# A change to a kernel

A Trainium2 kernel in raw Bass. Each change is traced through the code before it is run; then its result is given, and at the end why.

## The inputs

From the reference program:

~~~python
D_MODEL = 1024
BATCH = 1
SEQ = 256
DEPTH = 2
DEC_BATCH = 8
DEC_SEQ = 16
PAST_LEN = 128
CHUNK = 64
Q_BLOCK = 128
EPS = 1e-6
N_MOD = 6
POOL_GROUPS = 4
POOL_GDIM = 64
POOL_WIDTH = POOL_GROUPS * POOL_GDIM
POOL_WINDOWS = (2, 4, 8, 16)
POOL_HIST = max(POOL_WINDOWS) - 1
GMLP_GROUPS = 4
GMLP_GDIM = 64
GMLP_WIDTH = GMLP_GROUPS * GMLP_GDIM
GMLP_CHUNK = 128
ATT_HEADS = 4
ATT_QK_DIM = 64
ATT_V_DIM = 128
ATT_QK_WIDTH = ATT_HEADS * 2 * ATT_QK_DIM
ATT_WIDTH = ATT_HEADS * ATT_V_DIM
MIX_WIDTH = POOL_WIDTH + GMLP_WIDTH + ATT_WIDTH
IN_WIDTH = POOL_WIDTH + 2 * GMLP_WIDTH + 2 * ATT_QK_WIDTH + ATT_WIDTH
SPLIT_POINTS = (POOL_WIDTH, POOL_WIDTH + GMLP_WIDTH, POOL_WIDTH + 2 * GMLP_WIDTH,
                POOL_WIDTH + 2 * GMLP_WIDTH + ATT_QK_WIDTH,
                POOL_WIDTH + 2 * GMLP_WIDTH + 2 * ATT_QK_WIDTH)
REL_BUCKETS = 32
REL_MAX_DIST = 128
PEER_HEADS = 8
PEER_NKEYS = 128
PEER_EXPERTS = PEER_NKEYS * PEER_NKEYS
PEER_HALF = 128
PEER_TOPK = 16
def setup_inputs(seed: int = 0) -> dict:
    key = jax.random.key(seed)
    ks = jax.random.split(key, 32)
    f32 = jnp.float32
    D = D_MODEL
    def nrm(k, shape, s):
        return jax.random.normal(k, shape, f32) * s
    return {
        'x_prompt': nrm(ks[0], (BATCH, SEQ, D), 1.0),
        'x_sample': nrm(ks[1], (DEC_BATCH, DEC_SEQ, D), 1.0),
        'c_prompt': nrm(ks[2], (BATCH, D), 1.0),
        'c_sample': nrm(ks[3], (DEC_BATCH, D), 1.0),
        'cache_k': nrm(ks[4], (DEPTH, DEC_BATCH, PAST_LEN, ATT_HEADS, 2 * ATT_QK_DIM), 1.0),
        'cache_v': nrm(ks[5], (DEPTH, DEC_BATCH, PAST_LEN, ATT_HEADS, ATT_V_DIM), 1.0),
        'state_pool': nrm(ks[6], (DEPTH, DEC_BATCH, POOL_HIST, POOL_WIDTH), 1.0),
        'rel_bias': nrm(ks[7], (REL_BUCKETS, ATT_HEADS), 0.2),
        'w_ada': nrm(ks[8], (DEPTH, D, N_MOD * D), 0.5 * D ** -0.5),
        'b_ada': nrm(ks[9], (DEPTH, N_MOD * D), 0.02),
        'g_norm': 1.0 + nrm(ks[10], (DEPTH, 2, D), 0.05),
        'w_in': nrm(ks[11], (DEPTH, D, IN_WIDTH), D ** -0.5),
        'w_out': nrm(ks[12], (DEPTH, MIX_WIDTH, D), MIX_WIDTH ** -0.5),
        'w_pool': nrm(ks[13], (DEPTH, POOL_GROUPS, POOL_GDIM, POOL_GDIM), POOL_GDIM ** -0.5),
        's_pool': 1.0 + nrm(ks[14], (DEPTH, POOL_WIDTH), 0.1),
        'g_gv': 1.0 + nrm(ks[15], (DEPTH, GMLP_WIDTH), 0.05),
        'w_s': nrm(ks[16], (DEPTH, GMLP_GROUPS, GMLP_CHUNK, GMLP_CHUNK), GMLP_CHUNK ** -0.5),
        'b_s': 1.0 + nrm(ks[17], (DEPTH, GMLP_GROUPS, GMLP_CHUNK), 0.1),
        'g_qk': 1.0 + nrm(ks[18], (DEPTH, 2, ATT_QK_DIM), 0.05),
        'lam_vecs': nrm(ks[19], (DEPTH, 4, ATT_QK_DIM), 0.1),
        'g_sub': 1.0 + nrm(ks[20], (DEPTH, ATT_WIDTH), 0.05),
        'w_pq': nrm(ks[21], (DEPTH, D, PEER_HEADS * PEER_QDIM), D ** -0.5),
        'sub_keys': nrm(ks[22], (DEPTH, PEER_HEADS, 2, PEER_NKEYS, PEER_HALF), PEER_HALF ** -0.5),
        'u_tab': nrm(ks[23], (DEPTH, PEER_EXPERTS, D), D ** -0.5),
        'v_tab': nrm(ks[24], (DEPTH, PEER_EXPERTS, D), PEER_HEADS ** -0.5),
    }
def setup_inputs(seed=0):
    import zlib
    import numpy as np
    out = dict(_drawn_inputs(seed))
    spreads = {}
    factors = {'s_pool': 2.756, 'lam_vecs': 5.106, 'g_sub': 4.292, 'b_s': 3.014}
    for name, (base, spread) in spreads.items():
        noise = np.random.default_rng([zlib.crc32(name.encode()), seed]).standard_normal(out[name].shape)
        drawn = base * np.exp(spread * noise) if base else spread * noise
        out[name] = __import__('jax').numpy.asarray(drawn.astype(out[name].dtype))
    for name, factor in factors.items():
        out[name] = (out[name] * factor).astype(out[name].dtype)
    return out
~~~

## The kernel

This version passes the check below. Parts that the changes do not touch are left out, as marked.

~~~python
import math
from contextlib import ExitStack
import numpy as np
import concourse.bass as bass
from concourse import mybir
F32 = mybir.dt.float32
R32 = mybir.dt.float32r
BF16 = mybir.dt.bfloat16
U32 = mybir.dt.uint32
ALU = mybir.AluOpType
ACT = mybir.ActivationFunctionType
AX = mybir.AxisListType
DEPTH, D, P = 2, 1024, 128
SEQ, NB, NS, PAST = 256, 8, 16, 128
T = SEQ + NB * NS
TT = T // P
KD = D // P
EPS = 1e-6
HIST = 15
SEG = HIST + NS
LINE = HIST + SEQ + NB * SEG
NMOD = 6
C9 = 1 + NB
H = 4
# ... lines 25 to 27 left out
NK = 256
PH, TOPK, NKEY = 8, 16, 128
# ... lines 30 to 32 left out
DIST = 512
C_ID, C_ONE, C_BLK, C_MP, C_MS, C_IOTA, C_F128, C_F16, C_SEL, C_CNT = 0, 128, 256, 384, 512, 640, 768, 896, 1024, 1033
# ... lines 35 to 50 stand in the diff
                                        (14, True), (16, False), (15, True), (17, False), (16, True), (17, True)]
Z_AFTER = {u: n + 1 for n, u in enumerate(ZU)}
ZN = len(ZU)
# ... lines 54 to 63 stand in the diff
        here = [(nc.sbuf_base + 63) // 64 * 64]
        def at(name, shape, off, dt=F32):
            return nc.alloc_sbuf_tensor_at(name, [P] + shape, dt, offset=off)
        def own(name, shape, dt=F32):
            size = int(np.prod(shape)) * (2 if dt == BF16 else 4)
            t = at(name, shape, here[0], dt)
            here[0] += (size + 31) // 32 * 32
            return t
        def both(name, shape, off):
            return at(name, shape, off), at(name + "_lo", shape, off, R32)
        cst = own("cst", [C_N])
        par = [own(f"par{l}", [Q_N]) for l in range(DEPTH)]
        xT = own("xT", [KD, T])
        HH = here[0]
        hh = own("hh", [KD, T], R32)
        HT = here[0]
        hT = own("hT", [KD, T])
        hl = at("hl", [KD, T], HT, R32)
        mods = [own(f"mods{l}", [NMOD * KD, C9]) for l in range(DEPTH)]
        IT = here[0]
        iT = own("iT", [T])
# ... lines 85 to 91 stand in the diff
        A0 = here[0]
        B0 = A0 + 65536 + TT * H * NK * 4
        win_a, win_b = both("win_a", [KD, V_AT], A0), both("win_b", [KD, IN_W - V_AT], A0 + KD * V_AT * 4)
        ckT = at("ckT", [H, NB, PAST], A0)
        cv = at("cv", [NB, H * P], A0 + 16384)
        bias = at("bias", [TT, H, NK], A0 + 32768)
# ... lines 98 to 104 stand in the diff
        tb = at("tb", [PH, TOPK], r0 + 1024, U32)
        taf = at("taf", [PH, TOPK], r0 + 1536, BF16)
        tbf = at("tbf", [PH, TOPK], r0 + 2048, BF16)
        tv = at("tv", [PH, TOPK], r0 + 2560)
# ... lines 109 to 136 left out
        wsT = at("wsT", [2, H, P], W1 + 22528)
# ... lines 138 to 159 stand in the diff
        oneh = at("oneh", [DIST], HT)
# ... lines 161 to 163 left out
        bias0 = at("bias0", [TT, H, NK], HT)
# ... lines 165 to 172 stand in the diff
            return [sem(f"{name}{s}") for s in range(n)]
        ld_const, ld_x, ld_small, ld_attn, ld_wout, ld_bias, st_line, st_bias, st_out = (
# ... lines 175 to 186 stand in the diff
            sem(n) for n in ("sq_done", "ss_pe", "ms_done", "rt_done", "h_done", "x_done"))
        z_pe, z_ev, hist_zero, qpad_zero = sem("z_pe"), sem("z_ev"), sem("hist_zero"), sem("qpad_zero")
        qksq, qkss, qkms, qkrt, qk_done = (sem(n) for n in ("qksq", "qkss", "qkms", "qkrt", "qk_done"))
        pool_d, pool_pe, pool_ev = sem("pool_d"), sem("pool_pe"), sem("pool_ev")
        ws_done, vms_done, vrt_done, vn_done, gm_pe, gm_done = (
            sem(n) for n in ("ws_done", "vms_done", "vrt_done", "vn_done", "gm_pe", "gm_done"))
        lamdot, lamexp, qpad_done = sem("lamdot"), sem("lamexp"), sem("qpad_done")
        lg_pe, mx_done, exp_done, a_done, tr_pe, tr_ev, pv_pe = (
            sem(n) for n in ("lg_pe", "mx_done", "exp_done", "a_done", "tr_pe", "tr_ev", "pv_pe"))
# ... lines 196 to 207 stand in the diff
            def step(ins, s):
                ins.then_inc(s, 1)
# ... lines 210 to 217 stand in the diff
            return win_a[lo][:, :, c:c + w] if c < V_AT else win_b[lo][:, :, c - V_AT:c - V_AT + w]
        @block.sync
        def _(sp):
            for dst, src in ((cT, a["cT"]), (cst, a["cst"]), (par[0], a["par"][0]), (par[1], a["par"][1])):
                sp.dma_start(dst[:], src).then_inc(ld_const, 16)
# ... lines 223 to 230 left out
            def load_win(l, n):
                c = slice(WIN_AT[n], WIN_AT[n] + WIN_W)
                sp.dma_start(win_part(0, WIN_AT[n], WIN_W), a["win"][l, :, :, c]).then_inc(ld_win[min(n // 2, 2)], 16)
            for n in range(len(WIN_AT)):
                load_win(0, n)
            for l in range(DEPTH):
                L = l + 1
                if l == 0:
# ... lines 239 to 245 stand in the diff
                    sp.dma_start(line8[c][:, :, 0:HIST], a["spT"][l, :, c]).then_inc(ld_small, 16)
                sp.wait_ge(z_ev, ZN * l + Z_AFTER[Z_GV - 1, False])
                for c in range(2):
                    sp.dma_start(o["pool_p"][l, c], zaE[:, c, SEQ:SEQ + HIST]).then_inc(st_mix, 16)
                    sp.dma_start(o["pool_s"][l, c], line8[c][:, :, NS:SEG]).then_inc(st_mix, 16)
# ... lines 251 to 260 left out
                for t in range(TT):
                    sp.dma_start(o["v_out"][l, t], vtok[:, t, :]).then_inc(st_out, 16)
                sp.wait_ge(qk_done, 2 * L)
                sp.dma_start(o["k_out"][l], qkT[:, H:2 * H, :]).then_inc(st_out, 16)
                sp.wait_ge(pv_pe, TT * L)
                sp.wait_ge(mx_done, TT * L)
                sp.dma_start(wpq[0][0][:], a["wpq"][l, 0]).then_inc(ld_wpq[0], 16)
# ... lines 268 to 300 stand in the diff
            sp.wait_ge(st_out, 16 * (DEPTH * 4 + 1))
# ... lines 302 to 308 stand in the diff
                L = l + 1
# ... lines 310 to 316 stand in the diff
                        g.wait_ge(h_hi, KD * n + k + 1)
                        sub(hl[:, k], hT[:, k], hh[:, k].bitcast(F32), ALU.subtract).then_inc(h_lo, 1)
                def low(n, raw, lo, hi):
                    g.wait_ge(w_hi, WG * l + n + 1)
                    sub(lo, raw, hi.bitcast(F32), ALU.subtract).then_inc(w_lo, 1)
# ... lines 322 to 331 left out
                for n in range(2 * PH):
                    raw, lo = wpq[n // PH]
                    c = slice(n % PH * P, (n % PH + 1) * P)
# ... lines 335 to 356 stand in the diff
            act.dma_start(line_d, line[0:H, :]).then_inc(st_line, 16)
            act.wait_ge(st_line, 16)
            act.wait_ge(bias_init, 2)
            def toeplitz(q0, nq, t, k0, nk, first):
                src = bass.AP(line_d.tensor, DIST // 2 + first - (nq - 1), [[1, nq], [DIST, H], [1, nk]])
# ... lines 362 to 386 left out
            for l in range(DEPTH):
# ... lines 388 to 393 left out
                def high_in(n):
                    part = (0, 1, 2)[min(n // 4, 2)]
# ... lines 396 to 519 left out
                for u in range(2 * PH):
# ... lines 521 to 523 left out
                    copy(q2[u % 2][:], ps[:, u % 2, 0:T]).then_inc(q2_ev, 1)
                    if u + 2 < 2 * PH:
                        high_pq(u + 2)
# ... lines 527 to 635 stand in the diff
            chain = dve_chain
            tt, ts, stt, red = nc.vector.tensor_tensor, nc.vector.tensor_scalar, nc.vector.scalar_tensor_tensor, nc.vector.tensor_reduce
# ... lines 638 to 686 left out
            def residual(k, src, m, gate):
                stt(xT[:, k, 0:SEQ], src[:, 0:SEQ], m[:, gate + k, 0:1], xT[:, k, 0:SEQ], ALU.mult, ALU.add)
                gs = m[:, gate + k, 1:C9].unsqueeze(2).broadcast_to([P, NB, NS])
                step(tt(resid[:].rearrange("p (b s) -> p b s", b=NB), src[:, SEQ:T].rearrange("p (b s) -> p b s", b=NB), gs, ALU.mult), chain)
                step(tt(xT[:, k, SEQ:T], xT[:, k, SEQ:T], resid[:], ALU.add), x_done)
            for l in range(DEPTH):
# ... lines 693 to 786 left out
                for o_ in range(2):
                    dst = qpad[:].rearrange("p h (c o) q -> p h c o q", o=2)[:, :, :, o_, NS * o_:NS * o_ + NS]
# ... lines 789 to 808 left out
                iota = cst[:, C_IOTA:C_IOTA + NKEY]
                step(nc.vector.tensor_copy(iob[:], iota[:, 0:TOPK]), chain)
                for u in range(2 * PH):
                    dve.wait_ge(sc_ev, 2 * PH * l + u + 1)
                    for part in range(2):
# ... lines 814 to 820 left out
                        if part == 0:
# ... lines 822 to 828 stand in the diff
                    c0 = halves[:, :, 0, :].unsqueeze(3).broadcast_to([P, PH, TOPK, TOPK])
                    c1 = halves[:, :, 1, :].unsqueeze(2).broadcast_to([P, PH, TOPK, TOPK])
# ... lines 831 to 843 stand in the diff
                            step(ins, chain)
                    step(nc.vector.tensor_copy(st[:, 144:152], tv[:, :, 0]), chain)
                    step(tt(tv[:], tv[:], st[:, 144:152].unsqueeze(2).broadcast_to([P, PH, TOPK]), ALU.subtract), tvs_done)
# ... lines 847 to 851 left out
# ... lines 852 to 904 stand in the diff
            idn = cst[:, C_ID:C_ID + P]
            ones = cst[:, C_ONE:C_ONE + P]
# ... lines 907 to 917 left out
            for n in range(DEPTH * NMOD):
# ... lines 919 to 933 left out
                if n == FLIP:
                    pe.wait_ge(ld_bias, 16 * (2 + 2 * NB))
                    pe.wait_ge(line_ev, 1)
                    for m in range(2 * TT):
# ... lines 938 to 940 left out
                        src = brev[:, m // 2, m % 2 * 2:m % 2 * 2 + 2, :].rearrange("p h k -> p (h k)")
# ... lines 942 to 948 left out
            for l in range(DEPTH):
# ... lines 950 to 1121 left out
                for u in range(2 * PH):
# ... lines 1123 to 1125 left out
                    split_chunks(ps[:, u % 2, 0:T], WG * l + W_PQ + u, uhi[u % 2], wpq[u // PH][1][:, :, c], None if u else h_ready).then_inc(q2_pe, 1)
                    if u:
# ... lines 1128 to 1194 stand in the diff
    large = np.minimum(15, 8 + np.floor(2 * np.log2(np.maximum(n, 8) / 8) + 1e-9).astype(int))
# ... lines 1196 to 1217 left out
def kernel(x_prompt, x_sample, c_prompt, c_sample, cache_k, cache_v, state_pool, rel_bias, w_ada, b_ada,
# ... lines 1219 to 1222 left out
    A = np.asarray
    con = np.ascontiguousarray
# ... lines 1225 to 1235 left out
        np.repeat(A(b_s).reshape(DEPTH, 2, 2, P), 64, axis=2).transpose(0, 2, 1, 3).reshape(DEPTH, P, 2 * P),
# ... lines 1237 to 1241 left out
    given = {
# ... lines 1243 to 1253 left out
        "wsT": con(np.stack([ws, wss], axis=2)),
        "spT": con(A(state_pool).reshape(DEPTH, NB, HIST, 2, P).transpose(0, 4, 3, 1, 2)),
# ... lines 1256 to 1263 stand in the diff
        "v_out": (DEPTH, TT, P, H * P),
# ... lines 1265 to 1270 left out
    ins = {n: nc.dram_tensor(f"in_{n}", v.shape, F32, kind="ExternalInput").ap() for n, v in given.items()}
# ... lines 1272 to 1285 left out
~~~

## The check

Each version is built for the chip and then run in the instruction-level simulator with its race detector on. The run must end, and the outputs must be finite and agree with the reference within bounds. A version can fail by a data race, a semaphore race, a deadlock, NaN or inf, wrong values, a read of memory that it has not written, or a refusal by the build. The simulator fills memory that was never written with NaN and refuses most reads of bytes that still belong to an earlier tile.

## Change 1, to the kernel above

~~~diff
--- before.py
+++ after.py
@@ -35,16 +35,11 @@
 C_N = C_CNT + 2 * LINE
 Q_BADA, Q_GN, Q_SP, Q_GQK, Q_GSUB, Q_BS, Q_GGV, Q_LAM = 0, 48, 64, 66, 68, 72, 328, 584
 Q_N = Q_LAM + 256
-UR = 4
-PAIR = 2
-NTILE = NKEY
-PRE = 24
-POST = 8
-GT = 64
-NG = T // GT
-TPG = (NTILE - PRE - POST) // NG
-GP = 3
-TOK = 4
+NU = 8
+NV = 8
+QUAD = 32
+NBATCH = P // 4
+LAG = 16
 ZG = [768 + P * n for n in range(8)] + [P * n for n in (0, 1, 4, 5, 2, 3)] + [V_AT + P * n for n in range(4)]
 Z_GV, Z_U, Z_V = 10, 12, 14
 ZU = [(g, False) for g in range(12)] + [(10, True), (12, False), (11, True), (13, False), (14, False), (15, False),
@@ -54,10 +49,8 @@
 WG = len(ZG) + KD + 2 * PH
 WIN_W = 256
 WIN_AT = tuple(range(768, V_AT, WIN_W)) + tuple(range(0, 768, WIN_W)) + tuple(range(V_AT, IN_W, WIN_W))
-PIECES = TPG // UR
 FLIP = 7
 U_VMS, U_POOL, U_GM, U_LG = 16, 18, 20, 22
-SOFT = (1, 2, 4, 6)
 def build(nc, a, o):
     ctx = ExitStack()
     with ctx:
@@ -85,7 +78,7 @@
         jT = own("jT", [T])
         gT = own("gT", [T])
         lam = own("lam", [4 + 128])
-        zero = own("zero", [T], BF16)
+        idr = own("idr", [P], R32)
         st = own("st", [160])
         resid = own("resid", [NB * NS])
         iob = own("iob", [TOPK], BF16)
@@ -98,7 +91,6 @@
         wout, wout_lo = both("wout", [KD, D], A0 + 45056)
         skT = at("skT", [2 * PH, NKEY], A0 + 32768)
         wpq = [both("wpq0", [KD, D], A0), both("wpq1", [KD, D], A0 + 40960)]
-        gst = [at(f"gst{s}", [NKEY, GT], A0 + s * 32768) for s in range(2)]
         r0 = A0 + 65536
         ti = at("ti", [PH, TOPK], r0, U32)
         ta = at("ta", [PH, TOPK], r0 + 512, U32)
@@ -138,22 +130,20 @@
         wpl = at("wpl", [2, 64], W1 + 26624)
         assert W1 + 27136 <= nc.sbuf_usable_end, (W1 + 27136, nc.sbuf_usable_end)
         sc = at("sc", [TT, 2 * PH, NKEY], B0)
-        pick = [at(f"pick{t}", [3, P], B0 + t * 8192) for t in range(TT)]
+        pick = [at(f"pick{t}", [3, P], B0 + t * 1536) for t in range(TT)]
+        eU = [at(f"eU{t}", [P], B0 + 4608 + t * 512, U32) for t in range(TT)]
+        eV = [at(f"eV{t}", [P], B0 + 6144 + t * 512, U32) for t in range(TT)]
+        eF = at("eF", [P], B0 + 7680)
+        adot = [at(f"adot{t}", [P], B0 + 8192 + t * 512) for t in range(TT)]
+        wtok = [at(f"wtok{t}", [P], B0 + 9728 + t * 512) for t in range(TT)]
+        ysb = at("ysb", [D], B0 + 11264)
         cand = at("cand", [PH, TOPK, TOPK], B0 + 24576)
-        oh = [at(f"oh{s}", [TOK, 1 + GP, P], B0 + 24576 + s * 4096, BF16) for s in range(2)]
-        gP = [at(f"gP{n}", [T], B0 + 32768 + n * 1536) for n in range(GP)]
-        gR = at("gR", [T], B0 + 32768 + GP * 1536, BF16)
         eq = at("eq", [PH, TOPK, TOPK], B0 + 32768, BF16)
         q2 = [at(f"q2_{s}", [T], B0 + 40960 + s * 1536) for s in range(2)]
-        aout = [at(f"aout{s}", [PAIR, T], B0 + 40960 + s * 3072) for s in range(2)]
-        uring = [both(f"uring{s}", [KD, P], B0 + 47104 + s * 4096) for s in range(UR)]
         uhi = [at(f"uhi{s}", [KD, P], B0 + 63488 + s * 4096, R32) for s in range(2)]
-        vring = [both(f"vring{s}", [D], B0 + s * 4096) for s in range(UR)]
-        vhi = [at(f"vhi{s}", [D], B0 + 63488 + s * 4096, R32) for s in range(2)]
-        gin = [at(f"gin{s}", [NG, PAIR, GT], B0 + 16384 + s * 3072) for s in range(2)]
-        ain = [at(f"ain{s}", [PAIR, T], B0 + 31744 + s * 3072) for s in range(2)]
-        wv = [both(f"wv{s}", [PAIR, T], B0 + 25600 + s * 3072) for s in range(2)]
-        wvhi = [at(f"wvhi{s}", [PAIR, T], B0 + (22528, 37888)[s], R32) for s in range(2)]
+        uring = [at(f"uring{s}", [D], A0 + s * 4096) for s in range(NU)]
+        Wd = [at(f"Wd{s}", [P, QUAD], A0 + 32768 + s * 16384) for s in range(2)]
+        vring = [at(f"vring{s}", [D], B0 + 36864 + s * 4096) for s in range(NV)]
         wada = [at(f"wada{s}", [KD, D], B0 + s * KD * D * 4) for s in range(2)]
         mpart = [at(f"mpart{s}", [512], B0 + 65536 + s * 2048) for s in range(2)]
         cT = at("cT", [KD, 32], B0 + 69632)
@@ -165,8 +155,6 @@
         ps = ctx.enter_context(nc.psum_tensor("ps", [P, 8, 512], F32))
         line_d = nc.dram_tensor("bias_line", (H, DIST), F32, kind="Internal").ap()
         bias_d = nc.dram_tensor("bias_scratch", (P, TT, H, NK), F32, kind="Internal").ap()
-        act_d = nc.dram_tensor("act_scratch", (NTILE, P, T), F32, kind="Internal").ap()
-        gate_d = nc.dram_tensor("gate_scratch", (NG, P, NTILE, GT), F32, kind="Internal").ap()
         def sem(name):
             return ctx.enter_context(nc.semaphore(name))
         def sems(name, n):
@@ -175,12 +163,11 @@
             sem(n) for n in ("ld_const", "ld_x", "ld_small", "ld_attn", "ld_wout", "ld_bias", "st_line", "st_bias", "st_out"))
         ld_mask, ld_keys, st_mix = sem("ld_mask"), sem("ld_keys"), sem("st_mix")
         ld_ada, ld_win, ld_wpq = sems("ld_ada", 2), sems("ld_win", 3), sems("ld_wpq", 2)
-        ld_u, ld_v, ld_ag = sems("ld_u", UR), sems("ld_v", UR), sems("ld_ag", 2)
-        st_a, st_g = sems("st_a", 2), sems("st_g", 2)
+        ld_u, ld_v = sems("ld_u", NU), sems("ld_v", NV)
         silu_done, adm_pe, adm_ev, ada_used, ada_tr, mods_done = (
             sem(n) for n in ("silu_done", "adm_pe", "adm_ev", "ada_used", "ada_tr", "mods_done"))
-        flip_pe, flip_ev, line_pe, line_ev, bias_init, bias_done, zero_done = (
-            sem(n) for n in ("flip_pe", "flip_ev", "line_pe", "line_ev", "bias_init", "bias_done", "zero_done"))
+        flip_pe, flip_ev, line_pe, line_ev, bias_init, bias_done, idr_done = (
+            sem(n) for n in ("flip_pe", "flip_ev", "line_pe", "line_ev", "bias_init", "bias_done", "idr_done"))
         dve_chain = sem("dve_chain")
         w_hi, w_lo, w_used, h_hi, h_lo, y_hi, y_lo = (sem(n) for n in ("w_hi", "w_lo", "w_used", "h_hi", "h_lo", "y_hi", "y_lo"))
         sq_done, ss_pe, ms_done, rt_done, h_done, x_done = (
@@ -196,12 +183,10 @@
         apad_zero, past_pe, past_ev = sem("apad_zero"), sem("past_pe"), sem("past_ev")
         osq, oss, oms, ort, o_done, wo_pe = (sem(n) for n in ("osq", "oss", "oms", "ort", "o_done", "wo_pe"))
         q2_pe, q2_ev, sc_pe, sc_ev = sem("q2_pe"), sem("q2_ev"), sem("sc_pe"), sem("sc_ev")
-        tvs_done, texp_done, pick_done, pick_pe, pick_ev = (
-            sem(n) for n in ("tvs_done", "texp_done", "pick_done", "pick_pe", "pick_ev"))
-        u_hi, u_lo, u_used, u_pe, gelu_done = (sem(n) for n in ("u_hi", "u_lo", "u_used", "u_pe", "gelu_done"))
-        oh_done, g_pe, g_ev = sem("oh_done"), sem("g_pe"), sem("g_ev")
-        v_hi, v_lo, v_used, v_pe, vall_pe = (sem(n) for n in ("v_hi", "v_lo", "v_used", "v_pe", "vall_pe"))
-        wmul, wv_hi, wv_lo = sem("wmul"), sem("wv_hi"), sem("wv_lo")
+        tvs_done, texp_done, eu_done, ef_pe, ev_done = (sem(n) for n in ("tvs_done", "texp_done", "eu_done", "ef_pe", "ev_done"))
+        htok_pe, u_dot, gelu_done, w_done, w_pe, wd_zero, wd_done = (
+            sem(n) for n in ("htok_pe", "u_dot", "gelu_done", "w_done", "w_pe", "wd_zero", "wd_done"))
+        v_pe, y_ev, y_pe, y_add = sem("v_pe"), sem("y_ev"), sem("y_pe"), sem("y_add")
         block = ctx.enter_context(nc.Block())
         def counted(eng):
             count = {}
@@ -210,8 +195,6 @@
                 count[s.name] = count.get(s.name, 0) + 1
                 eng.wait_ge(s, count[s.name])
             return step
-        NPAIR = NTILE // PAIR
-        QUADS = T // TOK
         W_OUT, W_PQ = len(ZG), len(ZG) + KD
         line8 = [zaE[:, c, HIST + SEQ:LINE].rearrange("p (b s) -> p b s", b=NB) for c in range(2)]
         def win_part(lo, c, w):
@@ -239,7 +222,9 @@
                     sp.wait_ge(ada_tr, 2 * DEPTH * NMOD)
                     sp.wait_ge(mods_done, 2 * DEPTH)
                 else:
-                    sp.wait_ge(vall_pe, l)
+                    sp.wait_ge(v_pe, TT * NBATCH * l)
+                    for n in range(len(WIN_AT)):
+                        load_win(l, n)
                 sp.dma_start(wsT[:], a["wsT"][l]).then_inc(ld_small, 16)
                 sp.dma_start(wpl[:], a["wpool"][l]).then_inc(ld_small, 16)
                 for c in range(2):
@@ -268,33 +253,6 @@
                 sp.dma_start(skT[:], a["skT"][l]).then_inc(ld_keys, 16)
                 sp.wait_ge(wo_pe, KD * L)
                 sp.dma_start(wpq[1][0][:], a["wpq"][l, 1]).then_inc(ld_wpq[1], 16)
-                ub = NTILE * l
-                def load_u(e, s):
-                    sp.dma_start(uring[s][0][:], a["uT"][l, bass.ds(e, 1)].rearrange("i d k j -> d (i k) j")).then_inc(ld_u[s], 16)
-                sp.wait_ge(st_mix, 16 * 5 * L)
-                sp.wait_ge(st_out, 16 * 4 * L)
-                sp.wait_ge(h_done, 2 * KD * L)
-                for s in range(UR):
-                    load_u(s, s)
-                with sp.Fori(0, NTILE // UR - 1) as i:
-                    for s in range(UR):
-                        sp.wait_ge(u_pe, UR * i + (s + ub + 1))
-                        load_u(UR * i + (s + UR), s)
-                def load_v(e, s):
-                    sp.dma_start(vring[s][0][:], a["vt"][l, bass.ds(e, 1)].rearrange("i j d -> j (i d)")).then_inc(ld_v[s], 16)
-                sp.wait_ge(pick_pe, TT * L)
-                for s in range(UR):
-                    load_v(s, s)
-                for s in range(2):
-                    sp.wait_ge(st_g[s], 16 * PIECES * (NG // 2) * L)
-                cut = [3 * n for n in range(len(WIN_AT) + 1)] + [NTILE // UR - 1] if l + 1 < DEPTH else [0, NTILE // UR - 1]
-                for n, (lo, hi) in enumerate(zip(cut, cut[1:])):
-                    with sp.Fori(lo, hi) as i:
-                        for s in range(UR):
-                            sp.wait_ge(v_pe, UR * i + (s + ub + 1))
-                            load_v(UR * i + (s + UR), s)
-                    if l + 1 < DEPTH and n < len(WIN_AT):
-                        load_win(l + 1, n)
             sp.wait_ge(x_done, 2 * KD * DEPTH)
             sp.dma_start(o["y"], xT[:]).then_inc(st_out, 16)
             sp.wait_ge(st_mix, 16 * 5 * DEPTH)
@@ -302,7 +260,6 @@
         @block.gpsimd
         def _(g):
             sub = nc.gpsimd.tensor_tensor
-            g.memset(zero[:], 0.0).then_inc(zero_done, 1)
             g.memset(brev[:, 0, :, P:NK], NEG).then_inc(bias_init, 1)
             g.memset(brev[:, 2, :, P:NK], NEG).then_inc(bias_init, 1)
             for l in range(DEPTH):
@@ -310,7 +267,7 @@
                 if l == 0:
                     g.wait_ge(ada_tr, 2 * DEPTH * NMOD)
                 else:
-                    g.wait_ge(vall_pe, l)
+                    g.wait_ge(v_pe, TT * NBATCH * l)
                 g.memset(zaE[:, :, 0:HIST], 0.0).then_inc(hist_zero, 1)
                 def low_h(n):
                     for k in range(KD):
@@ -335,22 +292,43 @@
                     if n == 2:
                         low_h(2 * l + 1)
                     low(W_PQ + n, raw[:, :, c], lo[:, :, c], uhi[n % 2][:])
-                ub = NTILE * l
-                with g.Fori(0, NTILE // UR) as i:
-                    for s in range(UR):
-                        g.wait_ge(u_hi, UR * i + (s + ub + 1))
-                        sub(uring[s][1][:], uring[s][0][:], uhi[s % 2][:].bitcast(F32), ALU.subtract).then_inc(u_lo, 1)
-                with g.Fori(0, NTILE // UR) as i:
-                    for s in range(UR):
-                        g.wait_ge(v_hi, UR * i + (s + ub + 1))
-                        sub(vring[s][1][:], vring[s][0][:], vhi[s % 2][:].bitcast(F32), ALU.subtract).then_inc(v_lo, 1)
+                def gather_u(t, k):
+                    n = (TT * l + t) * P + k
+                    if n >= NU:
+                        g.wait_ge(u_dot, n - NU + 1)
+                    g.indirect_dma_start(uring[n % NU][:], None, a["u"], bass.IndirectOffsetOnAxis(ap=eU[t][:, k:k + 1], axis=0)).then_inc(ld_u[n % NU], 16)
+                def gather_v(t, m):
+                    n = (TT * l + t) * P + m
+                    if n >= NV:
+                        g.wait_ge(v_pe, n // 4 - NV // 4 + 1)
+                    tok = QUAD * (m % 4) + m // 4
+                    g.indirect_dma_start(vring[n % NV][:], None, a["v"], bass.IndirectOffsetOnAxis(ap=eV[t][:, tok:tok + 1], axis=0)).then_inc(ld_v[n % NV], 16)
+                g.wait_ge(sc_ev, 2 * PH * L)
+                g.wait_ge(eu_done, TT * l + 1)
+                for k in range(P):
+                    gather_u(0, k)
+                    if k == NU - 1:
+                        for s in range(2):
+                            g.memset(Wd[s][:], 0.0).then_inc(wd_zero, 1)
+                for t in range(1, TT):
+                    g.wait_ge(eu_done, TT * l + t + 1)
+                    g.wait_ge(ev_done, TT * l + t)
+                    for k in range(P):
+                        gather_u(t, k)
+                        if k >= LAG:
+                            gather_v(t - 1, k - LAG)
+                    for m in range(P - LAG, P):
+                        gather_v(t - 1, m)
+                g.wait_ge(ev_done, TT * L)
+                for m in range(P):
+                    gather_v(TT - 1, m)
         @block.scalar
         def _(act):
             step = counted(act)
             def copy(dst, src, **k):
                 return act.activation(dst, src, ACT.Copy, **k)
-            act.sem_inc(g_ev, 2)
             act.wait_ge(ld_const, 16 * 6)
+            copy(idr[:], cst[:, C_ID:C_ID + P]).then_inc(idr_done, 1)
             act.activation(cT[:], cT[:], ACT.Silu).then_inc(silu_done, 1)
             act.wait_ge(line_pe, 1)
             step(copy(line[0:H, :], ps[0:H, 7, :]), line_ev)
@@ -527,109 +505,42 @@
                     if u:
                         scores_out(u - 1)
                 scores_out(2 * PH - 1)
-                ub, pb, gb = NTILE * l, NPAIR * l, QUADS * l
-                def high_u(i, s):
-                    act.wait_ge(ld_u[s % UR], 16 * i + (16 * (s // UR) + 16 * (NTILE // UR) * l + 16))
-                    if isinstance(i, int) and UR * i + s < 2:
-                        act.wait_ge(w_used, WG * L)
-                        act.wait_ge(w_lo, WG * L)
-                    else:
-                        act.wait_ge(u_used, UR * i + (s + ub - 1))
-                        act.wait_ge(u_lo, UR * i + (s + ub - 1))
-                    copy(uhi[s % 2][:], uring[s % UR][0][:]).then_inc(u_hi, 1)
-                def gelu(i, s, first=False):
-                    act.wait_ge(u_pe, UR * i + (s + ub + 1))
-                    if s % 2 == 0 and not first:
-                        act.wait_ge(st_a[s // 2], 16 * i + 16 * (NPAIR // 2) * l)
-                    act.activation(aout[s // 2][:, s % 2, :], ps[:, s % 2, 0:T], ACT.Gelu).then_inc(gelu_done, 1)
-                    if s % 2:
-                        act.wait_ge(gelu_done, UR * i + (s + ub + 1))
-                        dst = act_d[bass.ds(UR * i + (s - 1), PAIR)].rearrange("i j t -> j i t")
-                        act.dma_start(dst, aout[s // 2][:]).then_inc(st_a[s // 2], 16)
                 def softmax(t):
                     act.wait_ge(tvs_done, TT * l + t + 1)
                     act.activation(tv[:], tv[:], ACT.Exp).then_inc(texp_done, 1)
-                high_u(0, 0)
-                high_u(0, 1)
-                for s in range(UR):
-                    high_u(0, s + 2)
-                    gelu(0, s, l == 0)
-                for t in range(TT):
-                    with act.Fori(SOFT[t], SOFT[t + 1]) as i:
-                        for s in range(UR):
-                            high_u(i, s + 2)
-                            gelu(i, s)
-                    softmax(t)
-                for t in range(TT):
-                    act.wait_ge(pick_pe, TT * l + t + 1)
-                    for k, dst in enumerate((iT, jT, gT)):
-                        ins = copy(dst[:, t * P:(t + 1) * P], ps[:, 4 + t, k * P:(k + 1) * P])
-                    ins.then_inc(pick_ev, 1)
-                def store_gates(n, at):
-                    src = gst[n % 2][:, bass.ds(at, NKEY // PIECES), :]
-                    act.dma_start(gate_d[n, :, bass.ds(at, NKEY // PIECES), :], src).then_inc(st_g[n % 2], 16)
-                for n in range(NG):
-                    stage = gst[n % 2]
-                    if n >= 2 or l:
-                        act.wait_ge(st_g[n % 2], 16 * PIECES * (n // 2 + NG // 2 * l))
-                    first = (PRE + TPG * n) // UR
-                    with act.Fori(first, first + PIECES) as i:
-                        for s in range(UR):
-                            high_u(i, s + 2)
-                            gelu(i, s)
-                            act.wait_ge(g_pe, UR * i + (gb - PRE + s + 1))
-                            src = ps[:, 2 + s % 2, :].rearrange("p (t i) -> p i t", t=TOK)
-                            copy(stage[:, :, bass.ds(UR * TOK * i + TOK * (s - PRE - TPG * n), TOK)], src).then_inc(g_ev, 1)
-                            if n and s == 1:
-                                store_gates(n - 1, i * (NKEY // PIECES) - first * (NKEY // PIECES))
-                    act.wait_ge(g_ev, gb + TPG * (n + 1) + 2)
-                def load_ag(p, s):
-                    act.dma_start(ain[s][:], act_d[bass.ds(p, PAIR)].rearrange("i j t -> j i t")).then_inc(ld_ag[s], 16)
-                    act.dma_start(gin[s][:], gate_d[:, :, bass.ds(p, PAIR), :].rearrange("n j i t -> j n i t")).then_inc(ld_ag[s], 16)
-                def high_v(i, s):
-                    act.wait_ge(ld_v[s % UR], 16 * i + (16 * (s // UR) + 16 * (NTILE // UR) * l + 16))
-                    if isinstance(i, int) and UR * i + s < 2:
-                        act.wait_ge(u_used, NTILE * L - 1 + s)
-                        act.wait_ge(u_lo, NTILE * L - 1 + s)
-                    else:
-                        act.wait_ge(v_used, UR * i + (s + ub - 1))
-                        act.wait_ge(v_lo, UR * i + (s + ub - 1))
-                    copy(vhi[s % 2][:], vring[s % UR][0][:]).then_inc(v_hi, 1)
-                def high_w(i, s, first=False):
-                    act.wait_ge(wmul, 2 * i + (s + pb + 1))
-                    if not first:
-                        act.wait_ge(v_pe, UR * i + (2 * s + ub - 2))
-                    copy(wvhi[s % 2][:], wv[s % 2][0][:]).then_inc(wv_hi, 1)
-                for n, e in enumerate(range(NTILE - POST, NTILE)):
-                    if n < PIECES:
-                        store_gates(NG - 1, n * (NKEY // PIECES))
-                    if e + 2 < NTILE:
-                        high_u(e // UR, e % UR + 2)
-                    elif e + 2 == NTILE:
-                        for s in range(2):
-                            act.wait_ge(st_a[s], 16 * (NPAIR // 2 * L - 2))
-                            act.wait_ge(st_g[s], 16 * PIECES * (NG // 2) * L)
-                            load_ag(PAIR * s, s)
-                        high_v(0, 0)
-                    else:
-                        high_v(0, 1)
-                    gelu(e // UR, e % UR)
-                high_w(0, 0, True)
-                for s in range(2):
-                    act.wait_ge(st_a[s], 16 * (NPAIR // 2) * L)
-                def weigh_pair(i, s, first=False, load=True):
-                    high_w(i, s + 1, first)
-                    if load:
-                        act.wait_ge(wmul, 2 * i + (s + pb + 1))
-                        load_ag(UR * i + PAIR * (s + 2), s)
-                    high_v(i, 2 * s + 2)
-                    high_v(i, 2 * s + 3)
-                for s in range(2):
-                    weigh_pair(0, s, s == 0)
-                with act.Fori(1, NPAIR // 2 - 1) as i:
-                    for s in range(2):
-                        weigh_pair(i, s)
-                weigh_pair(NPAIR // 2 - 1, 0, load=False)
+                def indices(t):
+                    act.wait_ge(ef_pe, TT * l + t + 1)
+                    copy(eV[t][:], ps[:, 6, 0:P]).then_inc(ev_done, 1)
+                def gelu(t):
+                    act.wait_ge(u_dot, (TT * l + t + 1) * P)
+                    act.activation(adot[t][:], adot[t][:], ACT.Gelu).then_inc(gelu_done, 1)
+                def diagonals(t):
+                    act.wait_ge(w_pe, TT * l + t + 1)
+                    act.wait_ge(wd_zero, 2 * L)
+                    if t == 2:
+                        act.wait_ge(v_pe, NBATCH * (TT * l + 1))
+                    dst = Wd[t % 2][:].rearrange("p (q c) m -> p q (c m)", q=4)[:, :, 0:QUAD * QUAD:QUAD + 1]
+                    copy(dst, ps[:, 7, 0:P].rearrange("p (q c) -> p q c", q=4)).then_inc(wd_done, 1)
+                def outputs(t):
+                    act.wait_ge(v_pe, NBATCH * (TT * l + t + 1))
+                    if t:
+                        act.wait_ge(y_pe, TT * l + t)
+                    copy(ysb[:], ps[:, 4:6, :].rearrange("p b d -> p (b d)")).then_inc(y_ev, 1)
+                softmax(0)
+                indices(0)
+                softmax(1)
+                indices(1)
+                gelu(0)
+                diagonals(0)
+                softmax(2)
+                indices(2)
+                gelu(1)
+                diagonals(1)
+                outputs(0)
+                gelu(2)
+                diagonals(2)
+                outputs(1)
+                outputs(2)
         @block.vector
         def _(dve):
             step = counted(dve)
@@ -822,7 +733,20 @@
                             for t in range(TT):
                                 ins = nc.vector.match_replace(sc[:, t, u, :], sv[:, t, u, k], sc[:, t, u, :], -3e38)
                             step(ins, chain)
-                for t in range(TT):
+                def dots(t, k0, k1):
+                    dve.wait_ge(htok_pe, TT * l + t + 1)
+                    hb = 2 * (t % 2)
+                    for k in range(k0, k1):
+                        n = (TT * l + t) * P + k
+                        dve.wait_ge(ld_u[n % NU], 16 * (n // NU + 1))
+                        nc.vector.tensor_tensor_reduce(uring[n % NU][:], uring[n % NU][:], ps[:, hb:hb + 2, :].rearrange("p b d -> p (b d)"), 1.0, 0.0,
+                                                       ALU.mult, ALU.add, adot[t][:, k:k + 1]).then_inc(u_dot, 1)
+                def weights(t):
+                    dve.wait_ge(gelu_done, TT * l + t + 1)
+                    tt(wtok[t][:], adot[t][:], pick[t][:, 2, :], ALU.mult).then_inc(w_done, 1)
+                def no_dots(i):
+                    pass
+                def experts(t, between):
                     n = TT * l + t + 1
                     step(nc.vector.tensor_copy(sif[:], si[:, t]), chain)
                     halves = sv[:, t].rearrange("p (h j) k -> p h j k", j=2)
@@ -831,13 +755,16 @@
                     step(tt(cand[:], c0, c1, ALU.add), chain)
                     flat = [cand[:, h].rearrange("p a b -> p (a b)") for h in range(PH)]
                     for part in range(2):
+                        between(3 * part)
                         k = slice(8 * part, 8 * part + 8)
                         for h in range(PH):
                             ins = nc.vector.max(tv[:, h, k], flat[h])
                         step(ins, chain)
+                        between(3 * part + 1)
                         for h in range(PH):
                             ins = nc.vector.max_index(ti[:, h, k], tv[:, h, k], flat[h])
                         step(ins, chain)
+                        between(3 * part + 2)
                         if part == 0:
                             for h in range(PH):
                                 ins = nc.vector.match_replace(flat[h], tv[:, h, k], flat[h], -3e38)
@@ -852,53 +779,45 @@
                     io = iob[:].unsqueeze(1).broadcast_to([P, PH * TOPK, TOPK])
                     e3 = eq[:].rearrange("p h a b -> p (h a) b")
                     for j, pos in enumerate((taf, tbf)):
+                        between(6 + j)
                         step(tt(e3, pos[:].rearrange("p h k -> p (h k)").unsqueeze(2).broadcast_to([P, PH * TOPK, TOPK]), io, ALU.is_equal), chain)
                         step(tt(eq[:], eq[:], sh[:, :, j, :].unsqueeze(2).broadcast_to([P, PH, TOPK, TOPK]), ALU.mult), chain)
                         step(red(pick[t][:, j, :], e3, AX.X, ALU.add), chain)
+                    if t:
+                        dve.wait_ge(ef_pe, n - 1)
+                    step(stt(eF[:], pick[t][:, 0, :], float(NKEY), pick[t][:, 1, :], ALU.mult, ALU.add), chain)
+                    step(ts(eF[:], eF[:], float(l * NKEY * NKEY), None, ALU.add), chain)
+                    step(nc.vector.tensor_copy(eU[t][:], eF[:]), eu_done)
                     dve.wait_ge(texp_done, n)
                     step(red(st[:, 144:152], tv[:], AX.X, ALU.add), chain)
                     step(recip(st[:, 144:152], st[:, 144:152]), chain)
-                    step(tt(pick[t][:, 2, :].rearrange("p (h k) -> p h k", h=PH), tv[:], st[:, 144:152].unsqueeze(2).broadcast_to([P, PH, TOPK]), ALU.mult), pick_done)
-                dve.wait_ge(pick_ev, TT * L)
-                gb, pb = QUADS * l, NPAIR * l
-                rest = gT
-                for n in range(GP - 1):
-                    step(nc.vector.tensor_copy(gR[:], rest[:]), chain)
-                    step(nc.vector.tensor_copy(gP[n][:], gR[:]), chain)
-                    step(tt(gP[n + 1][:], rest[:], gP[n][:], ALU.subtract), chain)
-                    rest = gP[n + 1]
-                def onehots(i, s, first):
-                    if not first:
-                        dve.wait_ge(g_pe, 2 * i + (s - 1 + gb))
-                    for k in range(TOK):
-                        tok = bass.ds(2 * TOK * i + (TOK * s + k), 1)
-                        ins = ts(oh[s][:, k, GP, :], iota, jT[:, tok], None, ALU.is_equal)
-                        for n in range(GP):
-                            ins = ts(oh[s][:, k, n, :], iota, iT[:, tok], gP[n][:, tok], ALU.is_equal, ALU.mult)
-                    ins.then_inc(oh_done, 1)
-                for s in range(2):
-                    onehots(0, s, True)
-                with dve.Fori(1, QUADS // 2) as i:
-                    for s in range(2):
-                        onehots(i, s, False)
-                dve.wait_ge(g_pe, QUADS * L)
-                def weigh(i, s, first=False):
-                    p1 = 2 * i + (s + pb + 1)
-                    dve.wait_ge(ld_ag[s], 32 * i + (32 * (NPAIR // 2) * l + 32))
-                    if not first:
-                        dve.wait_ge(v_pe, UR * i + (2 * s + NTILE * l - 2))
-                    av, wo = (x[:].rearrange("p i (n t) -> p i n t", n=NG) for x in (ain[s], wv[s][0]))
-                    tt(wo, av, gin[s][:].rearrange("p n i t -> p i n t"), ALU.mult).then_inc(wmul, 1)
-                    dve.wait_ge(wv_hi, p1)
-                    tt(wv[s][1][:], wv[s][0][:], wvhi[s][:].bitcast(F32), ALU.subtract).then_inc(wv_lo, 1)
-                for s in range(2):
-                    weigh(0, s, True)
-                with dve.Fori(1, NPAIR // 2) as i:
-                    for s in range(2):
-                        weigh(i, s)
-                dve.wait_ge(vall_pe, L)
-                for k in range(KD):
-                    residual(k, ps[:, k, :], mods[l], 5 * KD)
+                    step(tt(pick[t][:, 2, :].rearrange("p (h k) -> p h k", h=PH), tv[:], st[:, 144:152].unsqueeze(2).broadcast_to([P, PH, TOPK]), ALU.mult), chain)
+                def y_residual(t):
+                    dve.wait_ge(y_pe, TT * l + t + 1)
+                    m = mods[l]
+                    gate = 5 * KD
+                    for k in range(KD):
+                        src = ps[:, 2 + k // 4, k % 4 * P:(k % 4 + 1) * P]
+                        if t < 2:
+                            cols = slice(t * P, (t + 1) * P)
+                            ins = stt(xT[:, k, cols], src, m[:, gate + k, 0:1], xT[:, k, cols], ALU.mult, ALU.add)
+                            continue
+                        gs = m[:, gate + k, 1:C9].unsqueeze(2).broadcast_to([P, NB, NS])
+                        step(tt(resid[:].rearrange("p (b s) -> p b s", b=NB), src.rearrange("p (b s) -> p b s", b=NB), gs, ALU.mult), chain)
+                        step(tt(xT[:, k, SEQ:T], xT[:, k, SEQ:T], resid[:], ALU.add), x_done)
+                    if t < 2:
+                        step(ins, y_add)
+                experts(0, no_dots)
+                experts(1, lambda i: dots(0, 16 * i, 16 * i + 16))
+                dots(1, 0, LAG)
+                weights(0)
+                experts(2, lambda i: dots(1, LAG + 14 * i, LAG + 14 * i + 14))
+                dots(2, 0, LAG)
+                weights(1)
+                dots(2, LAG, P)
+                weights(2)
+                for t in range(TT):
+                    y_residual(t)
         @block.tensor
         def _(pe):
             mm = nc.tensor.matmul
@@ -1128,67 +1047,61 @@
                         scores(u - 1)
                 scores(2 * PH - 1)
                 pe.wait_ge(sc_ev, 2 * PH * L)
-                ub, pb, gb = NTILE * l, NPAIR * l, QUADS * l
-                def products(i, s, first=False):
-                    if not first:
-                        pe.wait_ge(gelu_done, UR * i + (s + ub - 1))
-                    pe.wait_ge(u_hi, UR * i + (s + ub + 1))
-                    out = ps[:, s % 2, 0:T]
+                def tokens(t):
+                    if t == 2:
+                        pe.wait_ge(u_dot, (TT * l + 1) * P)
                     for k in range(KD):
-                        mm(out, uhi[s % 2][:, k, :], hh[:, k, :], start=(k == 0), stop=False)
-                        ins = mm(out, uhi[s % 2][:, k, :], hl[:, k, :], start=False, stop=False)
-                    ins.then_inc(u_used, 1)
-                    pe.wait_ge(u_lo, UR * i + (s + ub + 1))
+                        out = ps[:, 2 * (t % 2) + k // 4, k % 4 * P:(k % 4 + 1) * P]
+                        mm(out, hh[:, k, t * P:(t + 1) * P], idr[:], start=True, stop=False)
+                        ins = mm(out, hl[:, k, t * P:(t + 1) * P], idr[:], start=False, stop=True)
+                    ins.then_inc(htok_pe, 1)
+                def turn_indices(t):
+                    pe.wait_ge(eu_done, TT * l + t + 1)
+                    if t:
+                        pe.wait_ge(ev_done, TT * l + t)
+                    nc.tensor.transpose(ps[:, 6, 0:P], eF[:], idn).then_inc(ef_pe, 1)
+                def turn_weights(t):
+                    pe.wait_ge(w_done, TT * l + t + 1)
+                    if t:
+                        pe.wait_ge(wd_done, TT * l + t)
+                    nc.tensor.transpose(ps[:, 7, 0:P], wtok[t][:], idn).then_inc(w_pe, 1)
+                def values_sum(t):
+                    pe.wait_ge(wd_done, TT * l + t + 1)
+                    if t:
+                        pe.wait_ge(y_ev, TT * l + t)
+                    for c in range(NBATCH):
+                        n = (TT * l + t) * P + 4 * c
+                        for q in range(4):
+                            pe.wait_ge(ld_v[(n + q) % NV], 16 * ((n + q) // NV + 1))
+                        for b in range(2):
+                            for q in range(4):
+                                ins = mm(ps[QUAD * q:QUAD * q + QUAD, 4 + b, :], Wd[t % 2][:, QUAD * q + c, :], vring[(n + q) % NV][:, b * 512:(b + 1) * 512],
+                                         start=(c == 0), stop=(c == NBATCH - 1), tile_position=(0, QUAD * q))
+                        ins.then_inc(v_pe, 1)
+                def turn_outputs(t):
+                    pe.wait_ge(y_ev, TT * l + t + 1)
+                    pe.wait_ge(u_dot, (TT * l + 2) * P)
+                    if t:
+                        pe.wait_ge(y_add, 2 * l + t)
                     for k in range(KD):
-                        ins = mm(out, uring[s][1][:, k, :], hh[:, k, :], start=False, stop=(k == KD - 1))
-                    ins.then_inc(u_pe, 1)
-                for s in range(UR):
-                    products(0, s, l == 0 and s < 2)
-                with pe.Fori(1, PRE // UR) as i:
-                    for s in range(UR):
-                        products(i, s)
-                for t in range(TT):
-                    pe.wait_ge(pick_done, TT * l + TT if t == 0 else TT * L)
-                    for k in range(3):
-                        ins = nc.tensor.transpose(ps[:, 4 + t, k * P:(k + 1) * P], pick[t][:, k, :], idn)
-                    ins.then_inc(pick_pe, 1)
-                with pe.Fori(PRE // UR, (NTILE - POST) // UR) as i:
-                    for s in range(UR):
-                        products(i, s)
-                        q = UR * i + (gb - PRE + s + 1)
-                        pe.wait_ge(oh_done, q)
-                        pe.wait_ge(g_ev, q)
-                        for k in range(TOK):
-                            for m in range(GP):
-                                ins = mm(ps[:, 2 + s % 2, k * P:(k + 1) * P], oh[s % 2][:, k, GP, :], oh[s % 2][:, k, m, :], start=(m == 0), stop=(m == GP - 1))
-                        ins.then_inc(g_pe, 1)
-                for e in range(NTILE - POST, NTILE):
-                    products(e // UR, e % UR)
-                pe.wait_ge(g_ev, QUADS * L + 2)
-                pe.wait_ge(pick_ev, TT * L)
-                pe.wait_ge(zero_done, 1)
-                for c in (*range(2, KD), 0, 1):
-                    if c < 2:
-                        pe.wait_ge(gelu_done, NTILE * L - 1 + c)
-                    mm(ps[:, c, 0:T], zero[:, 0:P], zero[:, 0:T], start=True, stop=False)
-                with pe.Fori(0, NTILE // UR) as i:
-                    for s in range(UR):
-                        w = s // 2
-                        pe.wait_ge(v_hi, UR * i + (s + ub + 1))
-                        if s % 2 == 0:
-                            pe.wait_ge(wv_lo, 2 * i + (w + pb + 1))
-                        for c in range(KD):
-                            vh = vhi[s % 2][:, c * P:(c + 1) * P]
-                            mm(ps[:, c, 0:T], vh, wvhi[w][:, s % 2, :], start=False, stop=False)
-                            ins = mm(ps[:, c, 0:T], vh, wv[w][1][:, s % 2, :], start=False, stop=False)
-                        ins.then_inc(v_used, 1)
-                        pe.wait_ge(v_lo, UR * i + (s + ub + 1))
-                        for c in range(KD):
-                            ins = mm(ps[:, c, 0:T], vring[s][1][:, c * P:(c + 1) * P], wvhi[w][:, s % 2, :], start=False, stop=False)
-                        ins.then_inc(v_pe, 1)
-                for c in range(KD):
-                    ins = mm(ps[:, c, 0:T], zero[:, 0:P], zero[:, 0:T], start=False, stop=True)
-                ins.then_inc(vall_pe, 1)
+                        ins = nc.tensor.transpose(ps[:, 2 + k // 4, k % 4 * P:(k % 4 + 1) * P], ysb[:, k * P:(k + 1) * P], idn)
+                    ins.then_inc(y_pe, 1)
+                pe.wait_ge(idr_done, 1)
+                tokens(0)
+                tokens(1)
+                turn_indices(0)
+                turn_indices(1)
+                tokens(2)
+                turn_weights(0)
+                values_sum(0)
+                turn_indices(2)
+                turn_weights(1)
+                turn_outputs(0)
+                values_sum(1)
+                turn_weights(2)
+                turn_outputs(1)
+                values_sum(2)
+                turn_outputs(2)
 def buckets():
     r = np.arange(-DIST // 2, DIST // 2)
     n = np.abs(r)
@@ -1256,8 +1169,8 @@
         "ckT": con(A(cache_k).transpose(0, 4, 3, 1, 2)),
         "cv": con(A(cache_v).reshape(DEPTH, NB, PAST, H * P).transpose(0, 2, 1, 3)),
         "skT": con(A(sub_keys).reshape(DEPTH, 2 * PH, NKEY, P).transpose(0, 3, 1, 2)),
-        "uT": con(A(u_tab).reshape(DEPTH, NTILE, P, KD, P).transpose(0, 1, 4, 3, 2)),
-        "vt": con(A(v_tab).reshape(DEPTH, NTILE, P, D)),
+        "u": con(A(u_tab).reshape(DEPTH * NKEY * NKEY, D)),
+        "v": con(A(v_tab).reshape(DEPTH * NKEY * NKEY, D)),
     }
     wanted = {
         "y": (P, KD, T),
~~~

### Trace

1. Hunks, in order.
- Constants: UR, PAIR, NTILE, GT and related names go; NU=8, NV=8, QUAD=32, NBATCH=32, LAG=16 arrive.
- SBUF: `zero` (768 B) becomes `idr` (512 B, R32). `gst`, `oh`, `gP`, `aout`, `vhi`, `gin`, `ain` and `wv` go. `pick`, `eU`, `eV`, `eF`, `adot`, `wtok`, `ysb` lie at B0..B0+15360. `uring` is A0..A0+32768, `Wd` A0+32768..65536, `vring` B0+36864..69632.
- DRAM scratch goes; the semaphores are replaced.
- sync: the load_u/load_v block goes, with its waits on `st_mix`, `st_out`, `h_done`, `u_pe`, `pick_pe`, `st_g`, `v_pe`. The layer-1 `load_win` moves to the layer's head behind `v_pe`.
- gpsimd: indirect gathers of u and v rows, memset of Wd.
- scalar: softmax, indices, gelu, diagonals, outputs.
- vector: dots, weights, split experts, y_residual.
- tensor: tokens, turn_indices, turn_weights, values_sum, turn_outputs.
- host: "u" and "v" become plain row tables.

2. Index values. `eF = pick0*128 + pick1`, plus `l*16384`, is at most 32767 and exact in fp32. The tables have 2*16384 rows, so the gathers stay in bounds. `eU[t][:, k]` gives each token (partition) its k-th expert. The transposed `eV[t][:, tok]` gives partition k the k-th expert of token tok.

3. tokens(t). `hh` and `hl` chunks times `idr` give h by token; chunk k goes to bank 2*(t%2)+k//4, column k%4*128, which is natural d order. Does `start=True` four times in one bank hurt? Each start clears bits, not data, over the bank (the Trainium skill's PSUM page), and each two-matmul group closes before the next opens, so finished columns stay. For t=2, banks 0 and 1 are reused after `u_dot >= (TT*l+1)*P`.

4. dots. The call points are 0..7. Tile 0: 8*16 = 128 columns. Tile 1: 16 + 8*14 = 128. Tile 2: 16 + 112. The operand pair is one SBUF tensor and one PSUM tensor, which is within VectorE's limit. Slot n%8: gather n waits `u_dot >= n-7`, and the dot waits `ld_u` at 16*(n//8+1). At n=8 these are 1 and 32. One semaphore per slot, so no two in-flight DMAs share one.

5. values_sum. m=4c+q names token 32q+c. Slice `0:1024:33` has 32 elements and lands on m=c of Wd row 32q+c. The matmul with M=32 writes partitions 32q..32q+31, accumulating c=0..31. Starts are per quadrant, so the four groups do not clear each other. Different column tiles may share a bank. Gather n=8 waits `v_pe >= 1`, n=12 waits 2, the last of tile 0 (n=127) waits 30; each releases the right batch of slots. The wait `ld_v` is 16*((n+q)//8+1).

6. Wd zeros. The off-diagonals need writing first: the gpsimd memsets come at k==7 after `sc_ev` 32*L, and `diagonals` waits `wd_zero` 2*L. For t=2 Wd[0] waits `v_pe` NBATCH*(TT*l+1). skT and wpq1 underneath are dead by then.

7. Deadlock? gpsimd at t=1, k=24 asks for gather_v(0,8), needing v_pe 1. That needs wd_done 1, w_pe 1, w_done 1, which DVE gives after dots(1,0,16); those rows were gathered at k<16. At t=2 the same pattern needs values_sum(1), thus y_ev 1 from outputs(0), which follows diagonals(1). PE's `turn_outputs(1)` needs y_add 2l+1 from y_residual(0), after weights(2); turn_weights(2) stands before it. Act's gelu(2) follows outputs(0), whose v_pe 32 is reached. The chain ends without a cycle.

8. x_done and y_add. y_residual(2) gives 8 x_done, matching the earlier residual's KD. y_add rises 2 per layer, and turn_outputs waits 2l+1 and 2l+2. Counts hold.

9. pick and the rest over `sc` (B0..B0+24576): pick[1] now sits in sc[0]. All top-k passes over sc precede experts(0), with `step` waits on the chain. No stale read here.

10. Next layer's loads. `v_pe >= 96` implies all Wd reads and, through weights(2), all dots are finished; win_a and win_b may be overwritten. `eF` reuse waits `ef_pe`. This also holds.

11. The removed waits. Before, SP ran `sp.wait_ge(st_mix, 16 * 5 * L)` and `sp.wait_ge(st_out, 16 * 4 * L)` ahead of load_u, which wrote B0+47104..63488. These told the later chain (ld_u to scalar, tensor, and so on) that the stores from `zaE`, `line8`, `vtok` and `qkT` had read their sources. Who waits now? The printed code has only `sp.wait_ge(st_mix, 16 * 5 * DEPTH)` and the final `st_out` wait at the very end.

12. Does anything else order them? The DMAs `v_out` (from vtok) and `k_out` (from qkT, 8*384*4 = 12288 B) are only issued by SP. Later SP loads of wpq[0], skT, wpq[1] follow in the queue, but the Trainium skill's DMA page says DMAs through one queue are not ordered in completion, and that only the completion semaphore orders them.

13. Which writes meet them? vring gathers now write B0+36864..69632, covering all of the range that the removed waits guarded, with `eu_done`, `ev_done`, `sc_ev` before them. The own() tensors printed sum to about 61 KiB, and B0 is 77824 bytes above A0. That leaves roughly 72 KiB from B0, where W1 and the stored buffers have to share space. Their exact addresses are in left-out lines.

14. Independent of address, layer 1 writes zaE, vtok and qkT again. In layer 1 these writes need layer 0's stores complete. Loading line8[...,0:15] misses the stored 16..30, but the later projection evictions write the stored columns, vtok and qkT. The printed chain from SP to those writes (v_pe, ld_win) contains no st_out or st_mix of layer 0. A wait in the left-out scalar or vector lines could close this; none is visible, and the former waits made one unnecessary.

15. Remaining legality. The four-way column tiling with fp32, tensor_tensor_reduce and the single-column offset operand show no violated rule. The Trainium skill does not say whether the builder accepts that exact `tile_position` form. Left-out lines naming a deleted semaphore cannot be checked.

16. Weighing. Arithmetic, slot counts and cross-engine order of the new expert path hold. The riskiest point is the loss of the `st_mix`/`st_out` waits: stores read vtok, qkT and zaE while gathers or layer 1 writes reach the same bytes, with nothing printed ordering them. That would be a data race whatever the real timing, first at the layer-0 vring gathers if the bytes overlap, else at layer 1's rewrites. A build refusal is a smaller possibility. The forecast is a data race.

Verdict before the run: it fails with a data race (chance of passing: 36 in 100).

### Result

The version passed the check. It also gave the right result on a Trainium2 chip.

## Why change 1 passed

A near version failed with a data race:

~~~text
RaceCondition: Single-core race (core 0)
WRITE(junk_137) without proper synchronization with prior op WRITE(junk_137) which is DVE instruction #535, but this WRITE is only synchronized with DVE instructions through #534.
Prior Instruction I-8608 : DVE TENSOR_TENSOR_REDUCE wait:S[ld_u0]>=16 out=[dt.bfloat16@junk_137_set:[[1024, 128], [1, 1024]], dt.float32@adot0_130_set:[[128, 128], [1, 1]]] in=[dt.float32@uring0_144_set:[[1024, 128], [1, 1024]], dt.float32@ps_set:[[4096, 128], [1, 1024]], 0, 1] isa_opcode=174 verify=True op_name=TENSOR_TENSOR_REDUCE rd1_en=True subdim=0 shape=CustomDveShape.TTSS imm2=0.0 row=1 perf_max=0 stateful=False 
[cut]
~~~

From that version to this one:

~~~diff
--- before.py
+++ after.py
@@ -138,5 +138,4 @@
         wtok = [at(f"wtok{t}", [P], B0 + 9728 + t * 512) for t in range(TT)]
         ysb = at("ysb", [D], B0 + 11264)
-        junk = at("junk", [D], B0 + 15360, BF16)
         cand = at("cand", [PH, TOPK, TOPK], B0 + 24576)
         eq = at("eq", [PH, TOPK, TOPK], B0 + 32768, BF16)
@@ -741,5 +740,5 @@
                         n = (TT * l + t) * P + k
                         dve.wait_ge(ld_u[n % NU], 16 * (n // NU + 1))
-                        nc.vector.tensor_tensor_reduce(junk[:], uring[n % NU][:], ps[:, hb:hb + 2, :].rearrange("p b d -> p (b d)"), 1.0, 0.0,
+                        nc.vector.tensor_tensor_reduce(uring[n % NU][:], uring[n % NU][:], ps[:, hb:hb + 2, :].rearrange("p b d -> p (b d)"), 1.0, 0.0,
                                                        ALU.mult, ALU.add, adot[t][:, k:k + 1]).then_inc(u_dot, 1)
                 def weights(t):
~~~

The tightest new place is the elementwise result of `tensor_tensor_reduce`. Only the sum in `adot[t][:, k:k + 1]` is wanted, but the instruction also writes 1024 elements. Here they go to `uring[n % NU][:]`, the slot it reads.

Consecutive dots write different slots. A slot returns after eight: gather n waits `g.wait_ge(u_dot, n - NU + 1)`, and dot n waits `dve.wait_ge(ld_u[n % NU], 16 * (n // NU + 1))`. For n=8 these are 1 and 32, so dot 0 has finished before the gather, which has landed before dot 8. The `adot` columns are disjoint.

In the near version every dot wrote the single `junk`. The wait on `ld_u` proves only that a gather landed, which needs no more than dot n-8, so dot n-1 may be unfinished. The message says this: the second write is "only synchronized with DVE instructions through #534", while the prior write of `junk` is #535, I-8608.

The deciding rule comes from the message: two writes of the same bytes on VectorE need a wait or an explicit drain between them. The Trainium skill's VectorE page measures the related read-after-write hazard; it does not measure this write-after-write.

The trace in hindsight. Steps 13, 14 and 16 went wrong. Step 13 says the gathers cover "all of the range that the removed waits guarded". They do cover the bytes that `load_u` wrote, B0+47104..63488, but that the stored buffers lie there is assumed; no printed address says so. Step 14 goes from "none is visible" to a missing order for writers that are not printed. Step 16 makes this a race "whatever the real timing". The passing run reports no race on these stores, so they are ordered or disjoint; which is not printed. Those steps had no printed pair of conflicting accesses.

Step 4 checked the inputs and slot waits but never the output operand. `uring[n % NU][:], uring[n % NU][:]` shows the in-place write, and its own numbers, 1 and 32, would have closed it.

Step 6 gives the `sc_ev` wait as 32*L; `g.wait_ge(sc_ev, 2 * PH * L)` with PH = 8 is 16*L, and the order it argues from is unchanged. Step 12 gives 12288 B beside `k_out`, which is eight rows of T in fp32; the stored slice `qkT[:, H:2 * H, :]` has only four, 4*384*4 = 6144 B per partition. Step 13 also leaves out that `eq` ends at B0+36864, exactly where `vring` starts, so gathers do not touch it during `experts`.

To carry over. When a VectorE reduction is repeated for its scalar result, check where its unused elementwise output goes: one scratch buffer needs a wait or an explicit drain between consecutive writes, while a ring slot written in place is covered if its refill waits for the earlier reduction and the next one waits for the refill.
